# A change to a kernel

A Trainium2 kernel in Tile for eight cores. Each change is traced through the code before it is run; then its result is given, and at the end why.

## The inputs

From the reference program:

~~~python
D_MODEL = 2048
BATCH = 1
SEQ = 256
DEPTH = 1
MIX_WIDTH = D_MODEL
ATTN_WIDTH = MIX_WIDTH // 2
N_ATTN_HEADS = 8
HEAD_DIM = ATTN_WIDTH // N_ATTN_HEADS
ROT_DIM = HEAD_DIM // 4
ROPE_THETA = 500000.0
MOBA_BLOCK = 256
MOBA_TOPK = 3
Q_CHUNK = 32
REC_WIDTH = MIX_WIDTH - ATTN_WIDTH
N_REC_BLOCKS = 16
REC_BLOCK_DIM = REC_WIDTH // N_REC_BLOCKS
CONV_WIDTH = 4
RGLRU_C = 8.0
IN_COLS = 3 * ATTN_WIDTH + 2 * REC_WIDTH
D_FF = ((8 * D_MODEL // 3 + 127) // 128) * 128
FFN_HALF = 0.5
EPS = 1e-6
kernel_name = "macaron_moba_rglru_hybrid_layer"
_drawn_inputs = setup_float32
def setup_float32(seed: int = 0) -> dict:
    key = jax.random.key(0)
    ks = jax.random.split(key, 32)
    f32 = jnp.float32
    L = DEPTH
    def nrm(k, shape, scale):
        return jax.random.normal(k, shape, f32) * scale
    def gain(k, n):
        return 1.0 + 0.05 * jax.random.normal(k, (L, n), f32)
    a0 = jax.random.uniform(ks[13], (L, REC_WIDTH), f32, 0.9, 0.999)
    return {
        "x": nrm(ks[0], (BATCH, SEQ, D_MODEL), 1.0),
        "ffn1_pre_g": gain(ks[1], D_MODEL),
        "ffn1_w_gate_up": nrm(ks[2], (L, D_MODEL, 2 * D_FF), D_MODEL ** -0.5),
        "ffn1_w_down": nrm(ks[3], (L, D_FF, D_MODEL), D_FF ** -0.5),
        "ffn1_post_g": gain(ks[4], D_MODEL),
        "mix_pre_g": gain(ks[5], D_MODEL),
        "w_in": nrm(ks[6], (L, D_MODEL, IN_COLS), D_MODEL ** -0.5),
        "conv_w": nrm(ks[7], (L, CONV_WIDTH, REC_WIDTH), CONV_WIDTH ** -0.5),
        "conv_b": nrm(ks[8], (L, REC_WIDTH), 0.01),
        "rg_w_a": nrm(ks[9], (L, N_REC_BLOCKS, REC_BLOCK_DIM, REC_BLOCK_DIM), REC_BLOCK_DIM ** -0.5),
        "rg_b_a": nrm(ks[10], (L, REC_WIDTH), 0.01),
        "rg_w_x": nrm(ks[11], (L, N_REC_BLOCKS, REC_BLOCK_DIM, REC_BLOCK_DIM), REC_BLOCK_DIM ** -0.5),
        "rg_b_x": nrm(ks[12], (L, REC_WIDTH), 0.01),
        "rg_lambda": jnp.log(a0) - jnp.log1p(-a0),
        "attn_out_g": gain(ks[14], ATTN_WIDTH),
        "rec_out_g": gain(ks[15], REC_WIDTH),
        "w_out": nrm(ks[16], (L, MIX_WIDTH, D_MODEL), MIX_WIDTH ** -0.5),
        "mix_post_g": gain(ks[17], D_MODEL),
        "ffn2_pre_g": gain(ks[18], D_MODEL),
        "ffn2_w_gate_up": nrm(ks[19], (L, D_MODEL, 2 * D_FF), D_MODEL ** -0.5),
        "ffn2_w_down": nrm(ks[20], (L, D_FF, D_MODEL), D_FF ** -0.5),
        "ffn2_post_g": gain(ks[21], D_MODEL),
    }
def setup_float32(seed=0):
    import zlib
    import numpy as np
    out = dict(_drawn_inputs(seed))
    spreads = {}
    factors = {'conv_b': 3.109, 'rg_b_a': 42.243, 'rg_b_x': 26.089, 'ffn2_post_g': 3.493}
    for name, (base, spread) in spreads.items():
        noise = np.random.default_rng([zlib.crc32(name.encode()), seed]).standard_normal(out[name].shape)
        drawn = base * np.exp(spread * noise) if base else spread * noise
        out[name] = __import__('jax').numpy.asarray(drawn.astype(out[name].dtype))
    for name, factor in factors.items():
        out[name] = (out[name] * factor).astype(out[name].dtype)
    return out
def setup_inputs():
    return {k: jnp.asarray(v).astype(jnp.bfloat16) for k, v in setup_float32(0).items()}
~~~

## The kernel

This version passes the check below.

~~~python
import numpy as np
import ml_dtypes
from contextlib import ExitStack
import concourse.bass as bass
from concourse import mybir
C8 = ("core_a", "core_b", "hbm")
BF = mybir.dt.bfloat16
F32 = mybir.dt.float32
I32 = mybir.dt.int32
ACT = mybir.ActivationFunctionType
ALU = mybir.AluOpType
AX = mybir.AxisListType
ENG = mybir.EngineType
EPS = 1e-6
GROUPS = [list(range(8))]
def input_shard_spec():
    return {
        "ffn1_w_down": (None, C8, None),
        "ffn2_w_down": (None, C8, None),
        "w_out": (None, None, C8),
        "conv_w": (None, None, C8),
        "conv_b": (None, C8),
        "rg_w_a": (None, C8, None, None),
        "rg_b_a": (None, C8),
        "rg_w_x": (None, C8, None, None),
        "rg_b_x": (None, C8),
        "rg_lambda": (None, C8),
        "attn_out_g": (None, C8),
        "rec_out_g": (None, C8),
    }
def _consts():
    cb = np.zeros((128, 576), np.float32)
    cb[:, 0:128] = 1.0 / 2048
    q = np.arange(128)
    cb[:, 128:256] = np.where(q[None, :] > q[:, None], -1e30, 0.0)
    for m in range(16):
        cb[m + 16, 256 + m] = -1.0
        cb[m, 256 + 16 + m] = 1.0
    for p in range(128):
        cb[p, 288 + p % 16] = 1.0
        cb[p, 304 + 8 * (p % 16) + 7] = 1.0
    for c in range(8):
        cb[c, 440 + c:568:8] = 1.0
    cb[:, 570] = 1.0 / 1024
    cs = np.zeros((32, 512), np.float32)
    inv = 500000.0 ** (-np.arange(0, 32, 2, dtype=np.float32) / np.float32(32))
    ang = np.arange(256, dtype=np.float32)[None, :] * inv.astype(np.float32)[:, None]
    cs[:, 0:256] = np.concatenate([np.cos(ang), np.cos(ang)], 0)
    cs[:, 256:512] = np.concatenate([np.sin(ang), np.sin(ang)], 0)
    t = np.arange(128) // 8
    ct = ((t[:, None] == t[None, :]) / 2048.0).astype(np.float32)
    return cb.astype(ml_dtypes.bfloat16), cs, ct
def kernel(tc, ins, outs):
    nc = tc.nc
    V, S, T, G, Y = nc.vector, nc.scalar, nc.tensor, nc.gpsimd, nc.sync
    pid = nc.sync.partition_id()
    cb_np, cs_np, ct_np = _consts()
    cb_d = nc.inline_tensor(cb_np, name="cbf16")
    cs_d = nc.inline_tensor(cs_np, name="cossin")
    ct_d = nc.inline_tensor(ct_np, name="ctok")
    with ExitStack() as es:
        es.enter_context(tc.manual_schedule(engines={ENG.PE, ENG.Activation, ENG.DVE, ENG.Pool}))
        wp = es.enter_context(tc.sbuf_pool(name="wts", bufs=1))
        cp = es.enter_context(tc.sbuf_pool(name="cst", bufs=1))
        ap = es.enter_context(tc.sbuf_pool(name="act", bufs=1))
        sp = es.enter_context(tc.sbuf_pool(name="scr", bufs=2))
        pp = es.enter_context(tc.psum_pool(name="ps", bufs=1))
        ep = tc.alloc_tile_pool(name="early", bufs=1)
        def bank(tag, dt=F32):
            return pp.tile([128, 512 if dt == F32 else 1024], dt, tag=tag, bufs=3, name="bk" + tag)
        def sbank(dt=F32):
            return pp.tile([128, 512 if dt == F32 else 1024], dt, tag="s", bufs=2, name="sbk")
        dmas = []
        def wload(out, in_, depth=3):
            d = Y.dma_start(out, in_)
            if len(dmas) >= depth:
                tc.add_manual_dep(
                    d.ins, dmas[-depth].ins.name,
                    mybir.DependencyInfo(mybir.DependencyClass.Sync, mybir.DependencyReason.DATA),
                    reason="few loads in flight",
                )
            dmas.append(d)
            return d
        def lnexp_tables():
            S.add_instruction(mybir.InstLoadActFuncSet(name=nc.get_next_instruction_name(), ins=[], outs=[], act_func_set_id=6))
        vec = lambda n: ins[n].rearrange("o (k p) -> (o k) p", p=128)
        lnexp_tables()
        ident = cp.tile([128, 128], BF, name="ident")
        G.memset(ident[:], 0.0)
        G.affine_select(ident[:], ident[:], pattern=[[-1, 128]], compare_op=ALU.not_equal, fill=1.0, base=0, channel_multiplier=1)
        warm = ep.tile([128, 512], BF, name="warm")
        V.memset(warm[:], 0.0)
        epst = cp.tile([128, 1], F32, name="epst")
        V.memset(epst[:], EPS)
        dumt = cp.tile([128, 1], F32, name="dumt")
        onef = cp.tile([128, 128], F32, name="onef")
        V.memset(onef[:], 1.0)
        def touch(f):
            S.activation(dumt[:], epst[:], f)
        xt = [ep.tile([128, 2048], BF, tag="xt", bufs=2, name="xt") for h in range(2)]
        x0 = ins["x"][0]
        vg = cp.tile([16, 128], BF, name="vg1")
        Y.dma_start(xt[0][:, 0:1024], x0[0:128, 0:1024])
        Y.dma_start(vg[:], vec("ffn1_pre_g"))
        Y.dma_start(xt[0][:, 1024:2048], x0[0:128, 1024:2048])
        GU = {1: [], 2: []}
        def load_gu(n, k):
            W = ins[f"ffn{n}_w_gate_up"][0].rearrange("(k p) (t c) -> p k t c", p=128, t=2)
            w = wp.tile([128, 2, 688], BF, tag="wgu", bufs=16, name="wgu")
            wload(w[:], W[:, k, :, bass.ds(pid * 688, 688)])
            GU[n].append(w)
        wd = [wp.tile([128, 5, 512], BF, name=f"wd{c}") for c in range(4)]
        wdt = wp.tile([48, 2048], BF, name="wdt")
        def load_d(n):
            W = ins[f"ffn{n}_w_down"][0]
            wload(wdt[:], W[640:688, :])
            for c in range(4):
                for j0, j1 in ((0, 3), (3, 5)):
                    wload(wd[c][:, j0:j1], W[128 * j0:128 * j1, 512 * c:512 * c + 512].rearrange("(j p) f -> p j f", p=128))
        load_gu(1, 0)
        load_gu(1, 1)
        wload(xt[1][:], x0[128:256, :])
        for k in range(2, 16):
            load_gu(1, k)
        load_d(1)
        win = [wp.tile([128, 16, 128], BF, name=f"win{s}") for s in range(5)]
        WI = ins["w_in"][0].rearrange("(k p) (s c) -> p k s c", p=128, s=5)
        xo = cp.tile([32, 2048], BF, name="xo")
        for i, s in enumerate((3, 0, 1, 4, 2)):
            for b in range(4):
                wload(win[s][:, 4 * b:4 * b + 4], WI[:, 4 * b:4 * b + 4, s, bass.ds(pid * 128, 128)], 4)
            if i == 0:
                for h in range(2):
                    wload(xo[16 * h:16 * h + 16, :], x0[bass.ds(pid * 16 + 128 * h, 16), :], 4)
        wout = wp.tile([128, 16, 256], BF, name="wout")
        WO = ins["w_out"][0].rearrange("(k p) c -> p k c", p=128)
        for b in range(4):
            wload(wout[:, 4 * b:4 * b + 4], WO[:, 4 * b:4 * b + 4])
        cb = cp.tile([128, 576], BF, name="cb")
        cs = cp.tile([32, 512], F32, name="cs")
        ct = cp.tile([128, 128], F32, name="ct")
        par = cp.tile([128, 128], BF, name="par")
        G.memset(par[:], 0.0)
        wab = cp.tile([128, 2, 128], BF, name="wab")
        G.memset(wab[:], 0.0)
        for i, n in enumerate(["ffn1_post_g", "mix_pre_g", "mix_post_g", "ffn2_pre_g"]):
            G.dma_start(par[16 * i:16 * i + 16, :], vec(n))
        G.dma_start(par[80:84, :], ins["conv_w"][0])
        for i, n in enumerate(["conv_b", "rg_b_a", "rg_b_x", "rg_lambda", "attn_out_g", "rec_out_g"]):
            G.dma_start(par[84 + i:85 + i, :], ins[n][:, :])
        G.dma_start(cb[:], cb_d[:, :])
        for i, n in enumerate(["rg_w_a", "rg_w_x"]):
            for b in range(2):
                G.dma_start(wab[64 * b:64 * b + 64, i, 64 * b:64 * b + 64], ins[n][0, b])
        G.dma_start(cs[:], cs_d[:, :])
        G.dma_start(ct[:], ct_d[:, :])
        gf8 = cp.tile([8, 256], BF, name="gf8")
        G.dma_start(gf8[:], ins["ffn2_post_g"].rearrange("o (c f) -> (o c) f", c=8))
        ones = cb[:, 0:128]
        mask = cb[:, 128:256]
        rotm = cb[0:32, 256:288]
        sel = cb[:, 288:304]
        spread = lambda c: cb[:, 311 - c:439 - c]
        rep8 = cb[0:8, 440:568]
        onec = cb[:, 570:571]
        def two(shape, dt, name):
            return [ap.tile(shape, dt, name=f"{name}{h}") for h in range(2)]
        recv = [[ap.tile([128, 512], BF, name=f"rv{h}{c}") for c in range(4)] for h in range(2)]
        hAB = [ap.tile([128, 8, 16, 16], BF, name=f"hAB{h}") for h in range(2)]
        mg = two([128, 8, 258], BF, "mg")
        yr = two([128, 256], BF, "yr")
        fin = [hAB[h][:].rearrange("p r k a -> p r (k a)") for h in range(2)]
        shared = [t[:] for hh in recv for t in hh]
        shared += [t[:] for l in (mg, yr, hAB) for t in l]
        cc = es.enter_context(tc.collective(replica_groups=GROUPS, shared_outs=shared, sems=32))
        nsem = [0]
        def xfer(out, in_, **kw):
            s = cc.sems[nsem[0]]
            nsem[0] += 1
            inc = cc.remote_dma_broadcast_einops(out, in_, remote_sem=s, **kw)
            cc.wait_inc(s, inc, acquire=[out])
        A2A = "R (S a) f -> S (R a) f"
        def newton(v, shape, pool, tag, iters=2):
            y = pool.tile(shape, F32, tag=tag + "y", name="rsy")
            t = pool.tile(shape, F32, tag=tag + "t", name="rst")
            V.tensor_scalar(y.bitcast(I32)[:], v.bitcast(I32)[:], -0.5, 1597463007.0, ALU.mult, ALU.add)
            for _ in range(iters):
                V.tensor_tensor(t[:], y[:], y[:], ALU.mult)
                V.scalar_tensor_tensor(t[:], t[:], -0.5, v[:], ALU.mult, ALU.mult)
                V.scalar_tensor_tensor(y[:], t[:], 1.5, y[:], ALU.add, ALU.mult)
            return y
        def act_rsqrt(src, shape, tag, scale=1.0):
            l = sp.tile(shape, F32, tag=tag, name="lnt")
            S.activation(l[:], src, ACT.Ln, scale=scale, bias=epst[:])
            S.activation(l[:], l[:], ACT.Exp, scale=-0.5)
            return l
        wps = bank("g")
        for _ in range(7):
            T.matmul(wps[:], warm[:, 0:128], warm[:], start=True, stop=True)
        hT = [ep.tile([128, 16, 128], BF, name=f"hT1_{h}") for h in range(2)]
        g1 = cp.tile([128, 16], F32, name="g1")
        def x_in(h, q):
            tp = sbank(BF)
            for k in range(4):
                kk = 4 * q + k
                T.transpose(tp[:, 128 * k:128 * k + 128], xt[h][:, 128 * kk:128 * kk + 128], ident[:])
            V.tensor_tensor(
                hT[h][:, 4 * q:4 * q + 4, :], tp[:, 0:512].rearrange("p (k t) -> p k t", k=4),
                g1[:, 4 * q:4 * q + 4].unsqueeze(2).broadcast_to([128, 4, 128]), ALU.mult)
        vps = sbank(BF)
        T.transpose(vps[:, 0:16], vg[:], ident[0:16, 0:16])
        V.tensor_copy(g1[:], vps[:, 0:16])
        for q in range(4):
            x_in(0, q)
        def gu_mm(w, hsrc, k, banks):
            st, en = k == 0, k == 15
            b0, b1, b2 = banks
            plan = []
            for t in range(2):
                for j in range(4):
                    o = 256 * t + 128 * (j % 2)
                    plan.append(((b0, b1)[j // 2][:, o:o + 128], w[:, t, 128 * j:128 * j + 128], t == 0 and j % 2 == 0))
            plan.append((b2[:, 0:128], w[:, 0, 512:640], True))
            plan.append((b2[:, 128:256], w[:, 1, 512:640], False))
            return [(0.067, lambda o=o, lw=lw, f=f: T.matmul(o, lw, hsrc, start=st and f, stop=en, skip_group_check=True))
                    for o, lw, f in plan]
        def gu_tail(ws, hsrc, k0, k1, bk):
            return [(0.042, lambda k=k, t=t: T.matmul(bk[64 * t:64 * t + 48, 256:384], ws[k][:, t, 640:688], hsrc(k), start=False,
                                                      stop=k == 15, skip_group_check=True, tile_position=(0, 64 * t)))
                    for k in range(k0, k1) for t in range(2)]
        def ffn_evict(h, banks, rbc):
            b0, b1, b2 = banks
            hid = ap.tile([128, 6, 128], BF, tag=f"hid{h}", name="hid")
            def glu(g, u, out, parts, cols, mid=None):
                if rbc is not None:
                    gs = sp.tile([128, 256], F32, tag="gs", bufs=3, name="gs")
                    gs = gs[0:parts, 0:cols]
                    if cols == 256:
                        V.tensor_tensor(gs.rearrange("p (j t) -> p j t", j=2), g.rearrange("p (j t) -> p j t", j=2),
                                        rbc[0:parts].unsqueeze(1).broadcast_to([parts, 2, 128]), ALU.mult)
                    else:
                        V.tensor_tensor(gs, g, rbc[0:parts], ALU.mult)
                    g = gs
                if mid is None:
                    th = sp.tile([128, 256], F32, tag="th", bufs=3, name="th")
                    mid = th[0:parts, 0:cols]
                S.activation(mid, g, ACT.Silu)
                yield
                V.tensor_tensor(out, mid, u, ALU.mult)
                yield
            th2 = sp.tile([128, 128], F32, tag="th2", bufs=1, name="th2")
            gl = [glu(bk[:, 0:256], bk[:, 256:512], hid[:, 2 * bi:2 * bi + 2, :].rearrange("p j t -> p (j t)"), 128, 256)
                  for bi, bk in ((0, b0), (1, b1))]
            gl.append(glu(b2[:, 0:128], b2[:, 128:256], hid[:, 4, :], 128, 128))
            gl.append(glu(b2[0:48, 256:384], b2[64:112, 256:384], hid[0:48, 5, :], 48, 128, th2[64:112, :]))
            next(gl[0])
            for i in range(4):
                if i < 3:
                    next(gl[i + 1])
                next(gl[i])
            return hid
        def down_items(h, hid, c, scale):
            st = {}
            sc = scale if scale is not None else 1.0
            two = c == 3
            cuts = ((0, 256), (256, 512)) if two else ((0, 512),)
            def mm(j):
                if j == 0:
                    st["bk"] = [bank("g") for _ in cuts]
                for (c0, c1), bk in zip(cuts, st["bk"]):
                    w = wd[c][:, j, c0:c1] if j < 5 else wdt[:, 512 * c + c0:512 * c + c1]
                    hh = hid()[:, j, :] if j < 5 else hid()[0:48, 5, :]
                    T.matmul(bk[:, 0:c1 - c0], hh, w, start=j == 0, stop=j == 5)
            def evict():
                part = sp.tile([128, 512], BF, tag="part", bufs=4, name="part")
                bk = st["bk"]
                if c % 2 == 0 or two:
                    V.tensor_scalar(part[:, 0:cuts[0][1]], bk[0][:, 0:cuts[0][1]], sc, None, ALU.mult)
                if c % 2 == 1:
                    c0 = 256 if two else 0
                    S.activation(part[:, c0:512], bk[-1][:, 0:512 - c0], ACT.Copy, scale=sc)
                xfer(recv[h][c][:], part[:], rearrange=A2A)
            return [(0.28, lambda j=j: mm(j)) for j in range(6)] + [(0, evict)]
        def run(items):
            for _, f in items:
                f()
        queue = []
        def fill(us):
            while queue and us > 0:
                c, f = queue.pop(0)
                f()
                us -= c
        bck = lambda t: t[:].unsqueeze(1).broadcast_to([128, 16, 16])
        bca = lambda col: col.unsqueeze(2).broadcast_to([128, 16, 16])
        def stats(sq):
            ps = sbank()
            for k in range(16):
                T.matmul(ps[:, 0:16], ones, sq[:, 16 * k:16 * k + 16], start=k == 0, stop=k == 15)
            return act_rsqrt(ps[:, 0:16], [128, 16], "lnn")
        def norm_chain(fps, fview, gview, oview, gpre, xres, xnew, hout):
            sq = sp.tile([128, 256], BF, tag="sq", bufs=3, name="sq")
            S.activation(sq[:], fps, ACT.Square)
            fg = sp.tile([128, 16, 16], F32, tag="fg", name="fg")
            V.tensor_tensor(oview(fg), fview, gview, ALU.mult)
            yield
            r = stats(sq)
            V.tensor_tensor(fg[:], fg[:], bck(r), ALU.mult)
            V.tensor_tensor(xnew[:], fg[:], xres[:], ALU.add)
            sq2 = sp.tile([128, 256], BF, tag="sq", bufs=3, name="sq")
            S.activation(sq2[:], xnew[:].rearrange("p k a -> p (k a)"), ACT.Square)
            hg = sp.tile([128, 16, 16], F32, tag="hg", bufs=2, name="hg")
            V.tensor_tensor(hg[:], xnew[:], bca(gpre), ALU.mult)
            yield
            r2 = stats(sq2)
            hm = sp.tile([128, 16, 16], BF, tag="hm", name="hm")
            V.tensor_tensor(hm[:], hg[:], bck(r2), ALU.mult)
            xfer(hout[:], hm[:], repeat="R p k a -> S p R k a")
            yield
        def ffn1_norm(h):
            ps = sbank()
            for k in range(16):
                T.matmul(ps[:, 16 * k:16 * k + 16], recv[h][k // 4][:, 128 * (k % 4):128 * (k % 4) + 128], sel,
                         start=True, stop=True)
            yield from norm_chain(ps[:, 0:256], ps[:, 0:256].rearrange("p (k a) -> p k a", k=16), bca(gpost1[:]),
                                  lambda t: t[:], gmixpre, xres_[h], x1[h], hAB[h])
        def mix_norm(h):
            jr = lambda v: v.rearrange("p (r j) a -> p j r a", j=2)
            ps = sbank()
            for j in range(2):
                T.matmul(ps[:, 128 * j:128 * j + 128], yr[h][:, 128 * j:128 * j + 128], ident[:], start=True, stop=True)
            yield from norm_chain(ps[:, 0:256], ps[:, 0:256].rearrange("p (j r a) -> p j r a", j=2, r=8), jr(bca(gmixpost)),
                                  lambda t: jr(t[:]), g2pre, x1[h], x2[h], hAB[h])
        rtok, rbc = [], []
        def x_stats(h):
            ssq = sp.tile([128, 2], F32, tag="ssq", name="ssq")
            junk = sp.tile([128, 1024], BF, tag="junk", bufs=1, name="junk")
            for i in range(2):
                S.activation(junk[:], xt[h][:, 1024 * i:1024 * i + 1024], ACT.Square, accum_out=ssq[:, i:i + 1])
            l = sp.tile([128, 1], F32, tag="ssl", name="ssl")
            S.activation(l[:], ssq[:, 0:1], ACT.Identity, bias=ssq[:, 1:2])
            r = cp.tile([128, 1], F32, name=f"rtok{h}")
            S.activation(r[:], l[:], ACT.Ln, scale=1.0 / 2048, bias=epst[:])
            S.activation(r[:], r[:], ACT.Exp, scale=-0.5)
            if h == 1:
                for i in range(2):
                    S.activation(xt[1][:, 1024 * i:1024 * i + 1024], xt[1][:, 1024 * i:1024 * i + 1024], ACT.Copy, scale=r[:])
                return
            dg = sp.tile([128, 128], F32, tag="dg", bufs=1, name="dg")
            S.activation(dg[:], ident[:], ACT.Copy, scale=r[:])
            rtok.append(r)
            yield
            ps = sbank()
            T.matmul(ps[:, 0:128], onef[:], dg[:], start=True, stop=True)
            rb = cp.tile([128, 128], F32, name=f"rbc{h}")
            V.tensor_copy(rb[:], ps[:, 0:128])
            rbc.append(rb)
            yield
        prm = cp.tile([128, 128], F32, name="prm")
        gpost1 = cp.tile([128, 16], F32, name="gpost1")
        spm = cp.tile([128, 4], F32, name="spm")
        m4 = cp.tile([128, 1], F32, name="m4")
        bh = cp.tile([128, 2], F32, name="bh")
        cdg = cp.tile([128, 4, 128], BF, name="cdg")
        gfin = cp.tile([128, 256], F32, name="gfin")
        xres_ = [cp.tile([128, 16, 16], F32, name=f"xres{h}") for h in range(2)]
        gmixpre, gmixpost, g2pre = prm[:, 16:32], prm[:, 32:48], prm[:, 48:64]
        cbias, gat, grc = prm[:, 84:85], prm[:, 88:89], prm[:, 89:90]
        def params():
            pps = sbank(BF)
            T.transpose(pps[:, 0:128], par[:], ident[:])
            V.tensor_copy(prm[:], pps[:, 0:128])
            lam = prm[:, 87:88]
            V.tensor_scalar(spm[:, 0:1], lam, -1.0, None, ALU.mult)
            V.tensor_tensor(spm[:, 1:2], spm[:, 0:1], lam, ALU.min)
            S.activation(spm[:, 1:2], spm[:, 1:2], ACT.Exp)
            S.activation(spm[:, 2:3], spm[:, 1:2], ACT.Ln, bias=1.0)
            touch(ACT.Silu)
            V.tensor_scalar(spm[:, 0:1], spm[:, 0:1], 0.0, None, ALU.max)
            V.tensor_scalar(gpost1[:], prm[:, 0:16], 0.5, None, ALU.mult)
            V.tensor_scalar(bh[:], prm[:, 85:87], 0.5, None, ALU.mult)
            for j in range(4):
                V.tensor_scalar(cdg[:, j, :], ident[:], prm[:, 80 + j:81 + j], None, ALU.mult)
            V.tensor_tensor(spm[:, 0:1], spm[:, 0:1], spm[:, 2:3], ALU.add)
            V.tensor_scalar(m4[:], spm[:, 0:1], -4.0, None, ALU.mult)
        gub = [[bank(t) for _ in range(3)] for t in "gb"]
        hid = [None, None]
        xs0 = x_stats(0)
        next(xs0)
        for k in range(16):
            if k == 1:
                for _ in x_stats(1):
                    pass
            run(gu_mm(GU[1][k], hT[0][:, k, :], k, gub[0]))
            if k == 3:
                next(xs0)
            if 5 <= k < 9:
                x_in(1, k - 5)
            if k == 13:
                params()
            queue += gu_mm(GU[1][k], hT[1][:, k, :], k, gub[1])
            if k % 4 == 3:
                if k < 15:
                    run(gu_tail(GU[1], lambda k: hT[0][:, k, :], k - 3, k + 1, gub[0][2]))
                queue += gu_tail(GU[1], lambda k: hT[1][:, k, :], k - 3, k + 1, gub[1][2])
            if 9 <= k < 15:
                fill(0.25)
        run(gu_tail(GU[1], lambda k: hT[0][:, k, :], 12, 16, gub[0][2]))
        hid[0] = ffn_evict(0, gub[0], rbc[0][:])
        def glu1():
            hid[1] = ffn_evict(1, gub[1], None)
            touch(ACT.Exp)
        lnexp_tables()
        fill(1.3)
        for c in range(4):
            run(down_items(0, lambda: hid[0], c, rtok[0][:]))
            if c < 3:
                fill(0.3)
        queue.append((0, glu1))
        for c in range(4):
            queue += down_items(1, lambda: hid[1], c, None)
        x1 = [cp.tile([128, 16, 16], F32, name=f"x1_{h}") for h in range(2)]
        x2 = [cp.tile([128, 16, 16], F32, name=f"x2_{h}") for h in range(2)]
        def own_x():
            xps = sbank(BF)
            for k in range(16):
                T.transpose(xps[:, 32 * k:32 * k + 32], xo[:, 128 * k:128 * k + 128], ident[0:32, 0:32])
            for h in range(2):
                V.tensor_copy(xres_[h][:], xps[:, 0:512].rearrange("p (k a) -> p k a", k=16)[:, :, 16 * h:16 * h + 16])
        own_x()
        n0 = ffn1_norm(0)
        fill(2.2)
        next(n0)
        fill(0.45)
        next(n0)
        fill(1.3)
        next(n0)
        fill(2.5)
        while hid[1] is None:
            fill(0.01)
        for k in range(16):
            load_gu(2, k)
        n1 = ffn1_norm(1)
        xf = {}
        xz = ap.tile([128, 16, 136], BF, name="xz")
        def own_tok(h):
            if h == 0:
                G.memset(xz[:], 0.0)
                gps = sbank()
                T.matmul(gps[:, 0:256], rep8, gf8[:], start=True, stop=True)
                V.tensor_scalar(gfin[:], gps[:, 0:256], 0.5, None, ALU.mult)
            G.tensor_copy(xz[:].rearrange("p k (a c) -> p k a c", c=8)[:, :, 0:16, 7], x2[h][:])
            ps = sbank()
            for kk in range(2):
                for c in range(8):
                    T.matmul(ps[:, 128 * kk:128 * kk + 128], xz[:, 2 * c + kk, 7 - c:135 - c], ident[:],
                             start=c == 0, stop=c == 7)
            xf[h] = cp.tile([128, 256], F32, name=f"xf{h}")
            S.copy(xf[h][:], ps[:, 0:256])
        ep.release()
        mp = es.enter_context(tc.sbuf_pool(name="mix", bufs=2, reuse_waits="tile"))
        xrb = mp.tile([128, 260], BF, bufs=1, name="xrb")
        V.memset(xrb[:, 0:3], 0.0)
        hrec = mp.tile([128, 256], F32, bufs=1, name="hrec")
        qk, vt = [], []
        v3 = lambda o: o.rearrange("p (r a) -> p r a", r=8)
        def proj(h, s, out):
            for k in range(16):
                T.matmul(v3(out), win[s][:, k, :], hAB[h][:, :, k, :], start=k == 0, stop=k == 15)
        def mixer(h):
            t0 = 128 * h
            nk = 128 * (h + 1)
            sc = 128.0 ** -0.5
            msg = ap.tile([128, 258], BF, name=f"msg{h}")
            mt = lambda shape, dt, tag, bufs=2: mp.tile(shape, dt, tag=tag, bufs=bufs, name=tag)
            xcb, xc = mt([128, 128], BF, "xcb"), mt([128, 128], F32, "xc")
            qkb = mp.tile([128, 2, 128], BF, bufs=1, name=f"qk{h}")
            ro = mt([32, 2, 2, 128], F32, "ro")
            tr = mt([128, 2, 128], F32, "tr")
            tv, av = mt([128, 128], F32, "tv"), mt([128, 128], F32, "av")
            gr, gq = mt([128, 128], F32, "gr"), mt([128, 128], F32, "gq")
            w2, uv = mt([128, 128], F32, "w2"), mt([128, 128], F32, "uv")
            mx = mt([128, 4], F32, "mx")
            pf, pb, pT = mt([128, 256], F32, "pf"), mt([128, 256], BF, "pb"), mt([128, 256], BF, "pT")
            vT = mt([128, 128], BF, "vT")
            vb = mp.tile([128, 128], BF, bufs=1, name=f"v{h}")
            rc = mt([128, 128], F32, "rc")
            sqr, sqa = mt([128, 128], BF, "sqr"), mt([128, 128], BF, "sqa")
            qk.append(qkb)
            vt.append(vb)
            st = {}
            def p_xr():
                bx = bank("b")
                proj(h, 3, bx[:, 0:128])
                S.copy(xrb[:, 3 + t0:3 + t0 + 128], bx[:, 0:128])
            def p_q():
                st["qk"] = bank("b")
                proj(h, 0, st["qk"][:, 0:128])
                bc = bank("b")
                for j in range(4):
                    T.matmul(bc[:, 0:128], cdg[:, j, :], xrb[:, t0 + j:t0 + j + 128], start=j == 0, stop=j == 3)
                S.activation(xcb[:], bc[:, 0:128], ACT.Identity, bias=cbias)
                V.tensor_scalar(xc[:], bc[:, 0:128], cbias, None, ALU.add)
            def p_k():
                bqk = st["qk"]
                proj(h, 1, bqk[:, 128:256])
                S.copy(qkb[:].rearrange("p s t -> p (s t)"), bqk[:, 0:256])
                cos = cs[:, t0:t0 + 128].unsqueeze(1).broadcast_to([32, 2, 128])
                V.tensor_tensor(ro[:, 0], bqk[0:32, 0:256].rearrange("p (s t) -> p s t", s=2), cos, ALU.mult)
            def gates():
                bgt = bank("b")
                for i in range(2):
                    T.matmul(bgt[:, 128 * i:128 * i + 128], wab[:, i, :], xcb[:], start=True, stop=True)
                for i in range(2):
                    S.activation(tr[:, i, :], bgt[:, 128 * i:128 * i + 128], ACT.Tanh, scale=0.5, bias=bh[:, i:i + 1])
                S.activation(tv[:], tr[:, 0, :], ACT.Tanh, scale=m4[:], bias=m4[:])
                S.activation(av[:], tr[:, 0, :], ACT.Exp, scale=m4[:], bias=m4[:])
            def rope():
                brt = sbank()
                T.matmul(brt[0:32, 0:256], rotm, qkb[0:32].rearrange("p s t -> p (s t)"), start=True, stop=True)
                sin = cs[:, 256 + t0:256 + t0 + 128].unsqueeze(1).broadcast_to([32, 2, 128])
                V.tensor_tensor(ro[:, 1], brt[0:32, 0:256].rearrange("p (s t) -> p s t", s=2), sin, ALU.mult)
                V.tensor_tensor(qkb[0:32], ro[:, 0], ro[:, 1], ALU.add)
            def p_gr():
                bg = bank("b")
                proj(h, 4, bg[:, 0:128])
                S.copy(gr[:], bg[:, 0:128])
                G.tensor_tensor(gq[:], gr[:], gr[:], ALU.mult)
                G.tensor_scalar(gq[:], gq[:], 0.044715, 1.0, ALU.mult, ALU.add)
                G.tensor_tensor(gq[:], gq[:], gr[:], ALU.mult)
            def p_v():
                bv = bank("b")
                proj(h, 2, bv[:, 0:128])
                S.copy(vT[:], bv[:, 0:128])
            def v_tok():
                bvt = sbank(BF)
                T.transpose(bvt[:, 0:128], vT[:], ident[:])
                S.copy(vb[:], bvt[:, 0:128])
            def mult():
                V.scalar_tensor_tensor(w2[:], tv[:], -1.0, tv[:], ALU.add, ALU.mult)
                V.scalar_tensor_tensor(uv[:], tr[:, 1, :], 1.0, xc[:], ALU.add, ALU.mult)
                V.scalar_tensor_tensor(uv[:], tv[:], -0.5 * 2.0 ** 0.5, uv[:], ALU.mult, ALU.mult)
                st["rm"] = newton(w2, [128, 128], mp, "rm")
                V.tensor_tensor(uv[:], uv[:], st["rm"][:], ALU.mult)
            def scores():
                bs = bank("b")
                if h == 1:
                    T.matmul(bs[:, 0:128], qkb[:, 0, :], qk[0][:, 1, :], start=True, stop=True)
                T.matmul(bs[:, t0:t0 + 128], ident[:], mask, start=True, stop=False)
                T.matmul(bs[:, t0:t0 + 128], qkb[:, 0, :], qkb[:, 1, :], start=False, stop=True)
                V.tensor_reduce(mx[:, 0:1], bs[:, 0:nk], AX.X, ALU.max)
                V.tensor_scalar(mx[:, 1:2], mx[:, 0:1], -sc, None, ALU.mult)
                S.activation(pf[:, 0:nk], bs[:, 0:nk], ACT.Exp, scale=sc, bias=mx[:, 1:2], accum_out=mx[:, 2:3])
            def probs():
                V.reciprocal(mx[:, 3:4], mx[:, 2:3])
                V.tensor_scalar(pb[:, 0:nk], pf[:, 0:nk], mx[:, 3:4], None, ALU.mult)
            def probs_t():
                bt = bank("b", BF)
                for b in range(h + 1):
                    T.transpose(bt[:, 128 * b:128 * b + 128], pb[:, 128 * b:128 * b + 128], ident[:])
                S.copy(pT[:, 0:nk], bt[:, 0:nk])
            def gelu():
                S.activation(gq[:], gq[:], ACT.Tanh, scale=0.7978845608028654)
            def rec():
                V.tensor_tensor_scan(hrec[:, t0:t0 + 128], av[:], uv[:], 0.0 if h == 0 else hrec[:, t0 - 1:t0],
                                     ALU.mult, ALU.add)
                V.scalar_tensor_tensor(gq[:], gq[:], 1.0, gr[:], ALU.add, ALU.mult)
                V.scalar_tensor_tensor(rc[:], gq[:], 0.5, hrec[:, t0:t0 + 128], ALU.mult, ALU.mult)
                S.activation(sqr[:], rc[:], ACT.Square)
                V.tensor_scalar(msg[:, 128:256], rc[:], grc, None, ALU.mult)
            def attend():
                bo = bank("b")
                for b in range(h + 1):
                    T.matmul(bo[:, 0:128], vt[b][:], pT[:, 128 * b:128 * b + 128], start=b == 0, stop=b == h)
                S.activation(sqa[:], bo[:, 0:128], ACT.Square)
                V.tensor_scalar(msg[:, 0:128], bo[:, 0:128], gat, None, ALU.mult)
            def send():
                s2 = sbank()
                T.matmul(s2[:, 1:2], sqr[:], onec, start=True, stop=True)
                T.matmul(s2[:, 0:1], sqa[:], onec, start=True, stop=True)
                V.tensor_copy(msg[:, 256:258], s2[:, 0:2])
                xfer(mg[h][:], msg[:], repeat="R p f -> S p R f")
            return locals()
        def out_proj(h):
            bo = bank("gb"[h])
            for i in range(2):
                for r in range(8):
                    T.matmul(bo[:, 256 * i:256 * i + 256], mg[h][:, r, 128 * i:128 * i + 128], wout[:, 8 * i + r, :],
                             start=r == 0, stop=r == 7)
            tot = mp.tile([128, 2], F32, tag="tot", name="tot")
            V.tensor_reduce(tot[:], mg[h][:, :, 256:258].rearrange("p r s -> p s r"), AX.X, ALU.add)
            V.tensor_scalar(tot[:], tot[:], EPS, None, ALU.add)
            ry = newton(tot, [128, 2], mp, "ry")
            ya = mp.tile([128, 256], F32, tag="ya", bufs=1, name="ya")
            S.activation(ya[:], bo[:, 0:256], ACT.Copy, scale=ry[:, 0:1])
            yb = mp.tile([128, 256], BF, tag="yb", name="yb")
            V.scalar_tensor_tensor(yb[:], bo[:, 256:512], ry[:, 1:2], ya[:], ALU.mult, ALU.add)
            xfer(yr[h][:], yb[:], rearrange=A2A)
        m0, m1 = mixer(0), mixer(1)
        do = lambda m, names: [m[n]() for n in names.split()]
        do(m0, "p_xr")
        fill(0.8)
        do(m0, "p_q")
        fill(0.5)
        do(m0, "p_k gates")
        fill(0.5)
        do(m0, "rope p_gr mult scores")
        fill(1.0)
        do(m0, "p_v probs gelu")
        lnexp_tables()
        do(m0, "probs_t v_tok rec attend")
        fill(0.8)
        do(m0, "send")
        fill(100)
        load_d(2)
        out_proj(0)
        next(n1)
        n0 = mix_norm(0)
        next(n0)
        next(n1)
        next(n0)
        next(n1)
        next(n0)
        touch(ACT.Tanh)
        do(m1, "p_xr p_q p_k gates p_gr rope p_v scores mult")
        own_tok(0)
        hid2 = [None, None]
        after = {0: "probs gelu v_tok probs_t", 2: "rec attend", 3: "send"}
        for h in range(2):
            bks = [bank("gb"[h]) for _ in range(3)]
            for k in range(16):
                run(gu_mm(GU[2][k], hAB[h][:, :, k, :], k, bks))
                if h == 0:
                    do(m1, after.get(k, ""))
                    if k == 3:
                        lnexp_tables()
                    if k == 9:
                        out_proj(1)
                        n1 = mix_norm(1)
                    if k == 12:
                        next(n1)
                    if k == 13:
                        next(n1)
                    if k == 15:
                        next(n1)
                        touch(ACT.Silu)
            run(gu_tail(GU[2], lambda k: hAB[h][:, :, k, :], 0, 16, bks[2]))
            hid2[h] = ffn_evict(h, bks, None)
            if h == 0:
                for c in range(4):
                    queue += down_items(0, lambda: hid2[0], c, None)
                fill(3 * 1.68)
        lnexp_tables()
        fp = mp
        def finish(h):
            bf_ = bank("b")
            for c in range(8):
                T.matmul(bf_[:, 0:256], spread(c), recv[h][c // 2][:, 256 * (c % 2):256 * (c % 2) + 256],
                         start=c == 0, stop=c == 7)
            jk = fp.tile([128, 256], BF, tag="jk", name="jk")
            fs = fp.tile([128, 1], F32, tag="fs", name="fs")
            S.activation(jk[:], bf_[:, 0:256], ACT.Square, accum_out=fs[:])
            fg = fp.tile([128, 256], F32, tag="fgf", name="fgf")
            V.tensor_tensor(fg[:], bf_[:, 0:256], gfin[:], ALU.mult)
            yield
            bst = sbank()
            T.matmul(bst[:, 0:1], ct[:], fs[:], start=True, stop=True)
            rf = act_rsqrt(bst[:, 0:1], [128, 1], "lnf")
            ob = fp.tile([128, 256], BF, tag="ob", name="ob")
            V.scalar_tensor_tensor(ob[:], fg[:], rf[:], xf[h][:], ALU.mult, ALU.add)
            xfer(fin[h], ob[:], repeat="R p f -> S p R f")
            od = outs[0][0][128 * h:128 * h + 128].rearrange("(r a) (c f) -> (a c) r f", r=8, c=8)
            for i in range(2):
                (nc.sync, nc.scalar)[i if h else 0].dma_start(od[:, 4 * i:4 * i + 4], fin[h][:, 4 * i:4 * i + 4, :])
            yield
        fill(100)
        for c in range(4):
            queue += down_items(1, lambda: hid2[1], c, None)
        fill(2.0)
        f0 = finish(0)
        next(f0)
        fill(0.7)
        next(f0)
        fill(100)
        own_tok(1)
        for _ in finish(1):
            pass
~~~

## The check

Each version is built for the chip and then run in the instruction-level simulator with its race detector on. The run must end, and the outputs must be finite and agree with the reference within bounds. A version can fail by a data race, a semaphore race, a deadlock, NaN or inf, wrong values, a read of memory that it has not written, or a refusal by the build. The simulator fills memory that was never written with NaN and refuses most reads of bytes that still belong to an earlier tile. Tile gives a tile its slot at its first write; tiles of one tag take their slots in the order in which the code first writes them, while other ready work may be reordered; a deadlock over slots is found when the kernel is built. The race detector takes semaphore waits and drains, with what follows from them, as order. Queue order serves between TensorE's matmuls and transposes, except in the row-tile case below; on another engine it does not order a compute instruction's write after an earlier compute instruction's read, whatever the distance. It also counts as data races, when nothing orders them, two engines on one PSUM bank and 32-partition quadrant, reads included; two matmuls from different row tiles of one tiling mode into one bank and quadrant; and two Pool instructions in which different Q7 cores both read or both write the same 16 partitions, the cores being counted from each operand's start partition. A wait on an engine's compute instruction covers its earlier compute instructions. Most reads of SBUF or PSUM bytes last written under another tensor's name are refused, padding included.

## Change 1, to the kernel above

~~~diff
--- before.py
+++ after.py
@@ -117,21 +117,21 @@
             for c in range(4):
                 for j0, j1 in ((0, 3), (3, 5)):
                     wload(wd[c][:, j0:j1], W[128 * j0:128 * j1, 512 * c:512 * c + 512].rearrange("(j p) f -> p j f", p=128))
+        xo = cp.tile([32, 2048], BF, name="xo")
         load_gu(1, 0)
         load_gu(1, 1)
         wload(xt[1][:], x0[128:256, :])
         for k in range(2, 16):
             load_gu(1, k)
+            if k == 12:
+                for h in range(2):
+                    wload(xo[16 * h:16 * h + 16, :], x0[bass.ds(pid * 16 + 128 * h, 16), :], 4)
         load_d(1)
         win = [wp.tile([128, 16, 128], BF, name=f"win{s}") for s in range(5)]
         WI = ins["w_in"][0].rearrange("(k p) (s c) -> p k s c", p=128, s=5)
-        xo = cp.tile([32, 2048], BF, name="xo")
-        for i, s in enumerate((3, 0, 1, 4, 2)):
+        for s in (3, 0, 1, 4, 2):
             for b in range(4):
                 wload(win[s][:, 4 * b:4 * b + 4], WI[:, 4 * b:4 * b + 4, s, bass.ds(pid * 128, 128)], 4)
-            if i == 0:
-                for h in range(2):
-                    wload(xo[16 * h:16 * h + 16, :], x0[bass.ds(pid * 16 + 128 * h, 16), :], 4)
         wout = wp.tile([128, 16, 256], BF, name="wout")
         WO = ins["w_out"][0].rearrange("(k p) c -> p k c", p=128)
         for b in range(4):
@@ -197,7 +197,7 @@
         wps = bank("g")
         for _ in range(7):
             T.matmul(wps[:], warm[:, 0:128], warm[:], start=True, stop=True)
-        hT = [ep.tile([128, 16, 128], BF, name=f"hT1_{h}") for h in range(2)]
+        hT = [(ep, cp)[h].tile([128, 16, 128], BF, name=f"hT1_{h}") for h in range(2)]
         g1 = cp.tile([128, 16], F32, name="g1")
         def x_in(h, q):
             tp = sbank(BF)
@@ -228,7 +228,7 @@
             return [(0.042, lambda k=k, t=t: T.matmul(bk[64 * t:64 * t + 48, 256:384], ws[k][:, t, 640:688], hsrc(k), start=False,
                                                       stop=k == 15, skip_group_check=True, tile_position=(0, 64 * t)))
                     for k in range(k0, k1) for t in range(2)]
-        def ffn_evict(h, banks, rbc):
+        def ffn_evict(h, banks, rbc, tanh=False):
             b0, b1, b2 = banks
             hid = ap.tile([128, 6, 128], BF, tag=f"hid{h}", name="hid")
             def glu(g, u, out, parts, cols, mid=None):
@@ -244,8 +244,13 @@
                 if mid is None:
                     th = sp.tile([128, 256], F32, tag="th", bufs=3, name="th")
                     mid = th[0:parts, 0:cols]
-                S.activation(mid, g, ACT.Silu)
-                yield
+                if tanh:
+                    S.activation(mid, g, ACT.Tanh, scale=0.5)
+                    yield
+                    V.scalar_tensor_tensor(mid, mid, 1.0, g, ALU.add, ALU.mult)
+                else:
+                    S.activation(mid, g, ACT.Silu)
+                    yield
                 V.tensor_tensor(out, mid, u, ALU.mult)
                 yield
             th2 = sp.tile([128, 128], F32, tag="th2", bufs=1, name="th2")
@@ -259,7 +264,7 @@
                     next(gl[i + 1])
                 next(gl[i])
             return hid
-        def down_items(h, hid, c, scale):
+        def down_items(h, hid, c, scale, only=None):
             st = {}
             sc = scale if scale is not None else 1.0
             two = c == 3
@@ -274,9 +279,10 @@
             def evict():
                 part = sp.tile([128, 512], BF, tag="part", bufs=4, name="part")
                 bk = st["bk"]
-                if c % 2 == 0 or two:
+                act = c % 2 == 1 if only is None else only
+                if not act or two:
                     V.tensor_scalar(part[:, 0:cuts[0][1]], bk[0][:, 0:cuts[0][1]], sc, None, ALU.mult)
-                if c % 2 == 1:
+                if act or two:
                     c0 = 256 if two else 0
                     S.activation(part[:, c0:512], bk[-1][:, 0:512 - c0], ACT.Copy, scale=sc)
                 xfer(recv[h][c][:], part[:], rearrange=A2A)
@@ -384,6 +390,14 @@
             V.tensor_scalar(m4[:], spm[:, 0:1], -4.0, None, ALU.mult)
         gub = [[bank(t) for _ in range(3)] for t in "gb"]
         hid = [None, None]
+        x1 = [cp.tile([128, 16, 16], F32, name=f"x1_{h}") for h in range(2)]
+        x2 = [cp.tile([128, 16, 16], F32, name=f"x2_{h}") for h in range(2)]
+        def own_x():
+            xps = sbank(BF)
+            for k in range(16):
+                T.transpose(xps[:, 32 * k:32 * k + 32], xo[:, 128 * k:128 * k + 128], ident[0:32, 0:32])
+            for h in range(2):
+                V.tensor_copy(xres_[h][:], xps[:, 0:512].rearrange("p (k a) -> p k a", k=16)[:, :, 16 * h:16 * h + 16])
         xs0 = x_stats(0)
         next(xs0)
         for k in range(16):
@@ -397,6 +411,11 @@
                 x_in(1, k - 5)
             if k == 13:
                 params()
+            if k == 15:
+                own_x()
+                gps = sbank()
+                T.matmul(gps[:, 0:256], rep8, gf8[:], start=True, stop=True)
+                V.tensor_scalar(gfin[:], gps[:, 0:256], 0.5, None, ALU.mult)
             queue += gu_mm(GU[1][k], hT[1][:, k, :], k, gub[1])
             if k % 4 == 3:
                 if k < 15:
@@ -407,8 +426,7 @@
         run(gu_tail(GU[1], lambda k: hT[0][:, k, :], 12, 16, gub[0][2]))
         hid[0] = ffn_evict(0, gub[0], rbc[0][:])
         def glu1():
-            hid[1] = ffn_evict(1, gub[1], None)
-            touch(ACT.Exp)
+            hid[1] = ffn_evict(1, gub[1], None, True)
         lnexp_tables()
         fill(1.3)
         for c in range(4):
@@ -417,37 +435,21 @@
                 fill(0.3)
         queue.append((0, glu1))
         for c in range(4):
-            queue += down_items(1, lambda: hid[1], c, None)
-        x1 = [cp.tile([128, 16, 16], F32, name=f"x1_{h}") for h in range(2)]
-        x2 = [cp.tile([128, 16, 16], F32, name=f"x2_{h}") for h in range(2)]
-        def own_x():
-            xps = sbank(BF)
-            for k in range(16):
-                T.transpose(xps[:, 32 * k:32 * k + 32], xo[:, 128 * k:128 * k + 128], ident[0:32, 0:32])
-            for h in range(2):
-                V.tensor_copy(xres_[h][:], xps[:, 0:512].rearrange("p (k a) -> p k a", k=16)[:, :, 16 * h:16 * h + 16])
-        own_x()
+            queue += down_items(1, lambda: hid[1], c, 0.5, True)
         n0 = ffn1_norm(0)
-        fill(2.2)
+        fill(1.9)
         next(n0)
         fill(0.45)
         next(n0)
         fill(1.3)
         next(n0)
-        fill(2.5)
-        while hid[1] is None:
-            fill(0.01)
-        for k in range(16):
-            load_gu(2, k)
+        touch(ACT.Tanh)
+        fill(2.6)
         n1 = ffn1_norm(1)
         xf = {}
         xz = ap.tile([128, 16, 136], BF, name="xz")
+        G.memset(xz[:], 0.0)
         def own_tok(h):
-            if h == 0:
-                G.memset(xz[:], 0.0)
-                gps = sbank()
-                T.matmul(gps[:, 0:256], rep8, gf8[:], start=True, stop=True)
-                V.tensor_scalar(gfin[:], gps[:, 0:256], 0.5, None, ALU.mult)
             G.tensor_copy(xz[:].rearrange("p k (a c) -> p k a c", c=8)[:, :, 0:16, 7], x2[h][:])
             ps = sbank()
             for kk in range(2):
@@ -538,9 +540,15 @@
             def mult():
                 V.scalar_tensor_tensor(w2[:], tv[:], -1.0, tv[:], ALU.add, ALU.mult)
                 V.scalar_tensor_tensor(uv[:], tr[:, 1, :], 1.0, xc[:], ALU.add, ALU.mult)
-                V.scalar_tensor_tensor(uv[:], tv[:], -0.5 * 2.0 ** 0.5, uv[:], ALU.mult, ALU.mult)
-                st["rm"] = newton(w2, [128, 128], mp, "rm")
-                V.tensor_tensor(uv[:], uv[:], st["rm"][:], ALU.mult)
+                V.scalar_tensor_tensor(uv[:], tv[:], -0.5 * 0.375 * 2.0 ** 0.5, uv[:], ALU.mult, ALU.mult)
+            def root():
+                y, p = mt([128, 128], F32, "ry3"), mt([128, 128], F32, "rp3")
+                V.tensor_scalar(y.bitcast(I32)[:], w2.bitcast(I32)[:], -0.5, 1597463007.0, ALU.mult, ALU.add)
+                V.tensor_tensor(p[:], y[:], y[:], ALU.mult)
+                V.tensor_tensor(uv[:], uv[:], y[:], ALU.mult)
+                V.tensor_tensor(p[:], p[:], w2[:], ALU.mult)
+                V.scalar_tensor_tensor(p[:], p[:], -10.0 / 3.0, p[:], ALU.add, ALU.mult)
+                V.scalar_tensor_tensor(uv[:], p[:], 5.0, uv[:], ALU.add, ALU.mult)
             def scores():
                 bs = bank("b")
                 if h == 1:
@@ -598,57 +606,64 @@
         m0, m1 = mixer(0), mixer(1)
         do = lambda m, names: [m[n]() for n in names.split()]
         do(m0, "p_xr")
-        fill(0.8)
+        fill(0.3)
         do(m0, "p_q")
-        fill(0.5)
-        do(m0, "p_k gates")
-        fill(0.5)
-        do(m0, "rope p_gr mult scores")
-        fill(1.0)
-        do(m0, "p_v probs gelu")
+        while hid[1] is None:
+            fill(0.01)
+        for k in range(16):
+            load_gu(2, k)
+        do(m0, "p_k gates rope")
+        fill(0.6)
+        do(m0, "p_gr scores mult probs root")
+        fill(0.6)
+        do(m0, "p_v gelu")
         lnexp_tables()
-        do(m0, "probs_t v_tok rec attend")
-        fill(0.8)
+        do(m0, "probs_t v_tok rec")
+        fill(0.6)
+        do(m0, "attend")
+        fill(0.6)
         do(m0, "send")
         fill(100)
         load_d(2)
+        next(n1)
         out_proj(0)
         next(n1)
         n0 = mix_norm(0)
-        next(n0)
         next(n1)
         next(n0)
-        next(n1)
+        next(n0)
+        do(m1, "p_xr")
         next(n0)
         touch(ACT.Tanh)
-        do(m1, "p_xr p_q p_k gates p_gr rope p_v scores mult")
-        own_tok(0)
+        do(m1, "p_q p_k gates")
         hid2 = [None, None]
-        after = {0: "probs gelu v_tok probs_t", 2: "rec attend", 3: "send"}
+        after = {0: "p_gr rope", 1: "p_v", 2: "scores mult probs root gelu v_tok", 4: "probs_t rec", 5: "attend", 6: "send"}
         for h in range(2):
             bks = [bank("gb"[h]) for _ in range(3)]
             for k in range(16):
                 run(gu_mm(GU[2][k], hAB[h][:, :, k, :], k, bks))
                 if h == 0:
                     do(m1, after.get(k, ""))
-                    if k == 3:
+                    if k == 6:
                         lnexp_tables()
-                    if k == 9:
+                    if k == 10:
+                        own_tok(0)
+                    if k == 11:
                         out_proj(1)
                         n1 = mix_norm(1)
-                    if k == 12:
-                        next(n1)
-                    if k == 13:
-                        next(n1)
-                    if k == 15:
-                        next(n1)
-                        touch(ACT.Silu)
             run(gu_tail(GU[2], lambda k: hAB[h][:, :, k, :], 0, 16, bks[2]))
             hid2[h] = ffn_evict(h, bks, None)
             if h == 0:
                 for c in range(4):
                     queue += down_items(0, lambda: hid2[0], c, None)
-                fill(3 * 1.68)
+                fill(1.0)
+                next(n1)
+                fill(0.6)
+                next(n1)
+                fill(1.5)
+                next(n1)
+                touch(ACT.Silu)
+                fill(2.0)
         lnexp_tables()
         fp = mp
         def finish(h):
~~~

### Trace

1. The hunks, in the diff's order.
 - `xo` is allocated earlier, and its two loads move from after `win[3]` to after `load_gu(1, 12)`.
 - `hT1_1` moves from pool `ep` to `cp`, 4096 bytes per partition.
 - `ffn_evict` gains a `tanh` form of SiLU.
 - `down_items` gains `only`, which picks the evicting engine.
 - `x1`, `x2` and `own_x` move up. `own_x` and the `gfin` matmul run at k == 15, on tag "s".
 - `glu1` uses tanh and drops `touch(ACT.Exp)`. Its down projection takes scale 0.5 and `only=True`.
 - The fills around `n0` change. The loop `while hid[1] is None` and `load_gu(2, k)` move behind the mixer's `p_xr` and `p_q`. The memset of `xz` moves up.
 - `mult` is split, and `root` is new with tags "ry3" and "rp3".
 - The order of the mixer, `out_proj`, `mix_norm` and `own_tok` changes (tags "b", "s", "g").

2. `xo`: does anything read it before its load? `own_x` at k == 15 transposes `xo[:, ...]`. Both loads are traced at k == 12 under the same name and cover rows 0–15 and 16–31. Tile orders the read after them, so this closes.

3. `hT1_1`: is the space enough? In bytes per partition:
 - wts: 44032 + 20480 + 4096 + 20480 + 8192 = 97280.
 - cst: about 21728 before, 25824 with `hT1_1`.
 - act: 8192 (recv) + 8192 (hAB) + 8256 (mg) + 1024 + 3072 + 4352 + 1088 = 34176.
 - scr: about 20288.
 - mix: about 32096, larger than early's 13312, whose place it takes.
 The sum is 209664. The Trainium skill's SBUF page gives about 208 KiB usable, so some 3 KB remain. Queue items still read `hT[1]` after `ep.release()`, and the move takes it out of that pool. `xt`, `warm` and `hT1_0` have no accesses left at that point.

4. Tanh form: is the value right? silu(g) = 0.5·g·(1 + tanh(g/2)). The code gives `(mid + 1) * g`, then times u, and the missing 0.5 is the `0.5` passed to `down_items`. For the last piece, `mid = th2[64:112]` lies in SBUF from partition 64 and `g = b2[0:48, 256:384]` in PSUM from 0. There is one PSUM input, and the Trainium skill's VectorE page has the compiler compare start partitions of SBUF inputs only. Nothing printed refuses it.

5. `only=True`: for c = 0, 1, 2, `act` is true and `two` false, so ScalarE writes `part[:, 0:512]`. For c = 3, `two` adds VectorE on columns 0–255 while ScalarE writes from 256, out of two different banks. All of `part` is written.

6. `root`: with p = w2·y², the cubic step is y·(15 − 10p + 3p²)/8 = 0.375·y·(p² − 10p/3 + 5). The code forms `(p − 10/3)·p`, then `(p + 5)·uv`, with 0.375 folded into `mult`. Here tv is negative, so w2 = (tv − 1)·tv is positive. The step's cubic convergence leaves an error far below bf16.

7. PSUM tag "b": does each new bank get a slot? `bank` gives `bufs=3`. The line `gub = [[bank(t) for _ in range(3)] for t in "gb"]` makes `gub[1]` three "b" tiles. All three are first written by the k = 0 items of `gu_mm(GU[1][k], hT[1][:, k, :], k, gub[1])`, so all slots are held. Their last readers are in `glu1`, through `ffn_evict(1, gub[1], None, True)`. The next "b" tile is the one in `p_xr`: `bx = bank("b")`, then `proj(h, 3, bx[:, 0:128])`. Is `glu1` emitted before `p_xr`? The old code ran `while hid[1] is None: fill(0.01)` ahead of the mixer; now the loop stands after `p_xr` and `p_q`. The fills have to be counted.

8. The queue ahead of `glu1` holds four groups of 40 `gu_mm` items at 0.067 and 8 tails at 0.042, in all 4 × (2.68 + 0.336) = 12.064.
 - k = 9..14: each `fill(0.25)` pops 4 items, 24 in all. Group 1 has 16 left.
 - `fill(1.3)`: 16 items cost 1.072, then 6 tails.
 - Three `fill(0.3)`: first 2 tails and 4 items, then 5, then 5. Group 2 has 26 items left.
 - `fill(1.9)`: 26 items cost 1.742, then 4 tails.
 - `fill(0.45)`: 4 tails, then 5 items of group 3.
 - `fill(1.3)`: 20 items. Group 3 has 15 left.
 - `fill(2.6)`: 15 items (1.005), 8 tails (0.336), then 19 items of group 4 (1.273).
 So 21 matmuls and 8 tails of group 4, cost 1.743, and then `glu1` are still queued when `do(m0, "p_xr")` runs.

9. What follows at `p_xr`? Its first matmul writes a fourth "b" tile and needs the slot of `gub[1][0]`. That slot is released only after the remaining group 4 matmuls and the Silu replacement's reads in `glu1`. Those matmuls are emitted after `p_xr` on TensorE, and `tc.manual_schedule(engines={ENG.PE, ENG.Activation, ENG.DVE, ENG.Pool})` keeps TensorE in the code's order. The matmul of `p_xr` waits on later instructions of its own queue. ScalarE repeats the cycle: `S.copy(xrb...)` of `p_xr` stands before the Tanh of `glu1` and waits for the stuck matmul.

10. Could a later line open the cycle? The following `fill(0.3)` emits 5 more matmuls, still short of `glu1`, and `p_q` asks for two more "b" banks. The loop that reaches `glu1` comes only after them. No slot of "b" is free at any point before.

11. Remaining places, briefly. `load_gu(2, k)` comes after `glu1` is emitted, so wgu's 16 slots have all their readers by then. `xz` is memset once before `own_tok(0)`. The `gfin` matmul reads `cb` and `gf8`, both loaded on the Pool queue earlier. The three `next(n1)` calls for `mix_norm(1)` now fall among the fills that follow `ffn_evict(0, ...)`, where they use "s" banks only.

12. Weighing: the values, space and operands hold. The wait of `p_xr` for a "b" bank whose remaining matmuls come later on the same in-order queue is fixed by counts, not by timing. The forecast is a deadlock over PSUM slots, found when the kernel is built.

Verdict before the run: it deadlocks (chance of passing: 5 in 100).

### Result

The version deadlocked.

~~~text
concourse.bass_interp.DeadlockException: Deadlock detected!
Tile wgu_1071 (needed by I-1072, InstDMACopy from kernel.py::75) is waiting for a slot of tag 'wgu' (without tag= or offset=, a tile's tag is its name) of pool 'wts' (bufs=16); all of that tag's slots are held by wgu_1047, wgu_1049, wgu_1051, wgu_1053, wgu_1055, wgu_1057, wgu_1059, wgu_1061, wgu_1063, wgu_1065, wgu_1067, wgu_1069, wgu_166, wgu_170, wgu_172, wgu_174.
Tile bkb_957 (needed by I-958, InstMatmult from kernel.py::470) is waiting for a slot of tag 'b' of pool 'ps' (bufs=3); all of that tag's slots are held by bkb_309, bkb_310, bkb_311.
If the tiles on a line above must be live at the same time, raise bufs= for their tag or give some of them another tag.
Core 0, ins I-959, InstMatmult from kernel.py::470 deadlocked waiting for instruction I-958, InstMatmult from kernel.py::470 to start in instruction I-959
Core 0, ins I-960, InstMatmult from kernel.py::470 deadlocked waiting for instruction I-959, InstMatmult from kernel.py::470 to start in instruction I-960
Core 0, ins I-968, InstMatmult from kernel.py::470 deadlocked waiting for instruction I-967, InstMatmult from kernels/tile_own_4
~~~

## Trying a fix

Steps 7 to 10 found it: `bkb_957`, needed by I-958, is `p_xr`'s bank, and `bkb_309` to `bkb_311` are `gub[1]`. The `wgu_1071` line follows from the same stalled readers. `glu1` must be emitted before `p_xr`, so the loop goes there.

~~~diff
--- before.py
+++ after.py
@@ -606,9 +606,9 @@
         m0, m1 = mixer(0), mixer(1)
         do = lambda m, names: [m[n]() for n in names.split()]
+        while hid[1] is None:
+            fill(0.01)
         do(m0, "p_xr")
         fill(0.3)
         do(m0, "p_q")
-        while hid[1] is None:
-            fill(0.01)
         for k in range(16):
             load_gu(2, k)
~~~

All readers of `gub[1]` and of the last wgu tiles now precede `p_xr`, and `load_gu(2, k)` still follows them. The next `fill(0.3)` pops two down-projection items on tag "g", which the mixer does not use. No tile is added. The remaining risk is a fault that the deadlock hid, such as the tanh form's operands starting at partitions 64 and 0, or the reordered norms. A pass is likely. Chance of passing: 86 in 100.

The patched version passed the check.

The patched version passed, so the fault is cured for the check; it was not run on a chip. The patch gives up one part of the change: `p_xr` and `p_q` no longer precede the rest of group 4 and `glu1`. "`glu1` must be emitted before `p_xr`" holds only while `p_xr` takes tag "b"; a free slot of another tag would serve `p_xr` too. While `p_q` takes two "b" banks itself, `glu1` would still have to be emitted before `p_q`. The pass covers the other hunks together and proves none of them alone.

## Why change 1 failed

A PSUM slot is freed only after the last access to its tile, so on an engine that keeps the code's order the next tile's first write must come after that engine's own accesses to the old tile, and after its instructions on which the accesses by other engines depend. The rule comes from the code, through `tc.manual_schedule`, and from the message, where I-959 waits for I-958 to start. Before the change, the loop that emitted `glu1` stood ahead of every `bank("b")` of the mixer.

On a chip. The build stops while the instructions are being ordered, so no program exists and nothing reaches a chip.

The trace in hindsight. The forecast was right. Steps 7 to 9 decided it. Recounted, 24, 16, 26 and 15 items hold at the stages given, as do the 21 matmuls and 8 tails left over, cost 1.743. The byte total 209664 is the sum of the terms given. Step 11 passes wgu by code order alone; that order is correct, and the wgu wait in the message is a consequence of the stuck matmuls. The cubic root and the tanh form were not reached by the failing run; the patched version keeps them and passed.

To carry over. When a change moves the code that drains a queue of deferred work behind new users of a PSUM tag, count what the fills have emitted by then and check that, for the live tile whose slot is to be taken, no remaining access is or depends on an instruction that stands behind the next first write on that in-order engine.
